# A change to a kernel

A Trainium2 kernel in raw Bass. Each change is traced through the code before it is run; then its result is given, and at the end why.

## The inputs

From the reference program:

~~~python
D_MODEL = 1024
BATCH = 1
SEQ = 2048
DEPTH = 1
DEC_BATCH = 8
DEC_SEQ = 1
PAST_LEN = 16384
PAGE_SIZE = 128
D_A = D_MODEL // 2
D_B = D_MODEL // 2
D_MIX = D_A + D_B
N_POOL = 4
POOL_WINDOWS = (2, 4, 8, 16)
POOL_GC = D_A // N_POOL
POOL_BUF = max(POOL_WINDOWS) - 1
HEAD_DIM = 128
N_HEADS_B = D_B // HEAD_DIM
D_QKV = 3 * D_B
CONV_K = 4
GDN_CHUNK = 64
D_IN = 2 * D_A + D_QKV + D_B + 2 * N_HEADS_B
EPS = 1e-6
kernel_name = 'hybrid_pool_gdn_decoder_step'
_drawn_inputs = setup_inputs
def setup_inputs(seed: int = 0) -> dict:
    key = jax.random.key(seed)
    ks = jax.random.split(key, 20)
    def nrm(k, shape, s):
        return jax.random.normal(k, shape, jnp.float32) * s
    dt = jnp.exp(jax.random.uniform(ks[16], (DEPTH, N_HEADS_B), jnp.float32, math.log(1e-3), math.log(1e-1)))
    return {
        'x_prompt': nrm(ks[0], (BATCH, SEQ, D_MODEL), 1.0),
        'x_sample': nrm(ks[1], (DEC_BATCH, DEC_SEQ, D_MODEL), 1.0),
        'c_prompt': nrm(ks[2], (BATCH, D_MODEL), 1.0),
        'c_sample': nrm(ks[3], (DEC_BATCH, D_MODEL), 1.0),
        'state_pool': nrm(ks[4], (DEPTH, DEC_BATCH, POOL_BUF, D_A), 1.0),
        'state_conv': nrm(ks[5], (DEPTH, DEC_BATCH, CONV_K - 1, D_QKV), 1.0),
        'state_ssm': nrm(ks[6], (DEPTH, DEC_BATCH, N_HEADS_B, HEAD_DIM, HEAD_DIM), 0.05),
        'w_ada': nrm(ks[7], (DEPTH, D_MODEL, 3 * D_MODEL), 0.1 * D_MODEL ** -0.5),
        'b_ada': nrm(ks[8], (DEPTH, 3 * D_MODEL), 0.01),
        'pre_norm_w': 1.0 + nrm(ks[9], (DEPTH, D_MODEL), 0.05),
        'post_norm_w': 1.0 + nrm(ks[10], (DEPTH, D_MODEL), 0.05),
        'w_in': nrm(ks[11], (DEPTH, D_MODEL, D_IN), D_MODEL ** -0.5),
        'conv_w': nrm(ks[12], (DEPTH, CONV_K, D_QKV), CONV_K ** -0.5),
        'pool_w': nrm(ks[13], (DEPTH, N_POOL, POOL_GC, POOL_GC), POOL_GC ** -0.5),
        'pool_scale': 1.0 + nrm(ks[14], (DEPTH, D_A), 0.05),
        'a_log': jnp.log(jax.random.uniform(ks[15], (DEPTH, N_HEADS_B), jnp.float32, 1.0, 16.0)),
        'dt_bias': dt + jnp.log(-jnp.expm1(-dt)),
        'o_norm_w': 1.0 + nrm(ks[17], (DEPTH, HEAD_DIM), 0.05),
        'w_out': nrm(ks[18], (DEPTH, D_MIX, D_MODEL), D_MIX ** -0.5),
    }
def setup_inputs(seed=0):
    import zlib
    import numpy as np
    out = dict(_drawn_inputs(seed))
    spreads = {}
    factors = {'post_norm_w': 8.0, 'pool_scale': 8.0, 'o_norm_w': 8.0}
    for name, (base, spread) in spreads.items():
        noise = np.random.default_rng([zlib.crc32(name.encode()), seed]).standard_normal(out[name].shape)
        drawn = base * np.exp(spread * noise) if base else spread * noise
        out[name] = __import__('jax').numpy.asarray(drawn.astype(out[name].dtype))
    for name, factor in factors.items():
        out[name] = (out[name] * factor).astype(out[name].dtype)
    return out
~~~

## The kernel

This version passes the check below. Parts that the changes do not touch are left out, as marked.

~~~python
from contextlib import ExitStack
import concourse.bass as bass
from concourse import mybir
F32 = mybir.dt.float32
F32R = mybir.dt.float32r
BF16 = mybir.dt.bfloat16
ALU = mybir.AluOpType
ACT = mybir.ActivationFunctionType
AX = mybir.AxisListType
P = 128
DM = 1024
KT = DM // P
SEQ = 2048
BT = 512
NB = SEQ // BT
C = 128
NC = BT // C
H = 4
NQ = 12
# ... lines 20 to 22 left out
NS = 8
NW = 32
OUT = 24
EPS = 1e-6
BS = 32
NBK = P // BS
LEVELS = (32, 64)
NL = len(LEVELS)
# ... lines 31 to 33 left out
PARTS = 8 * (OUT - NQ)
HEAD = 28
# ... lines 36 to 42 stand in the diff
WS = 3
# ... lines 44 to 57 left out
    def __init__(self, sem, per, step=1, credit=None, at=0, turns=1):
        self.sem, self.per, self.step = sem, per, step
        self.credit = per if credit is None else credit
        self.at, self.turns = at, turns
# ... lines 62 to 67 left out
    for sc, q, at in ((r - 1, 0, 0), (r - 2, 3, 3), (r - 1, 1, 2), (r - 1, 2, 4)):
# ... lines 69 to 75 left out
        sc, q = scan_step(r, p)
# ... lines 77 to 89 left out
def pool_after(n):
    if n >= PARTS or n % 8 != 7:
# ... lines 92 to 100 stand in the diff
def absent(kind, it):
    return (kind in FIRST_JOBS and it != 0) or (kind == "xf" if it == NB - 1 else kind in SAMPLE_JOBS)
def psum_jobs(it):
    jobs = []
# ... lines 105 to 121 left out
    for slot, (c, p, sc, q, parts) in enumerate(PLAN):
# ... lines 123 to 141 left out
        if sc is not None:
            jobs += {0: [("ks", sc), ("qs", sc)], 1: [("u", sc)], 2: [("mv", sc), ("su", sc)],
                     3: [("ot", sc)]}[q]
            if sc == NC - 1 and q == 2:
                jobs += [("out", 0), ("out", 1)]
# ... lines 147 to 154 stand in the diff
            jobs.append(("so", 1))
# ... lines 156 to 160 left out
    jobs = [(kind, n) for kind, n in jobs if not absent(kind, it)]
# ... lines 162 to 172 left out
    return jobs, banks
# ... lines 174 to 181 stand in the diff
    out = []
    for slot, (c, p, sc, q, parts) in enumerate(PLAN):
        for n in parts:
            out += {0: ["pg2"], 32: ["pg3"], 64: ["pg4a", "pg4"]}.get(n, [])
        for name, at in SAMPLE_SLOT.items():
# ... lines 187 to 191 left out
    for slot, (c, p, sc, q, parts) in enumerate(PLAN):
        for n in parts:
            out += [f"pj{NQ + n // 8}"] if n < PARTS and n % 8 == 0 else []
        for name, job in (("conv", "silu"), ("gate", "z_tanh")):
# ... lines 196 to 203 left out
    return out
# ... lines 205 to 211 stand in the diff
    ctx = ExitStack()
    with ctx:
        def sb(name, shape, dt=F32):
            return ctx.enter_context(nc.sbuf_tensor(name, shape, dt))
        def over(name, base, offset, shape, dt=F32):
            return nc.alloc_sbuf_tensor_at(name, shape, dt, offset=base + offset)
# ... lines 218 to 220 left out
        def event(name, per, step=1, credit=None):
            return Event(ctx.enter_context(nc.semaphore(name)), per, step, credit)
        def chain(name, per, *steps):
            shared = ctx.enter_context(nc.semaphore(name))
            return [Event(shared, per, at=i, turns=len(steps)) for i in range(len(steps))]
        def sem(name):
            return ctx.enter_context(nc.semaphore(name))
        KB = 1024
# ... lines 229 to 246 left out
        hhi = over("hhi", rd, 0, [P, KT, BT], F32R)
        hlo = over("hlo", rd, 16 * KB, [P, KT, BT], F32R)
        re_ = region("region_e", 40 * KB)
        rf = region("region_f", 4 * KB)
        htmp = over("htmp", rf, 0, [P, 2, BT])
# ... lines 252 to 258 stand in the diff
        spt = over("spt", rw, 0, [2 * NS, WR, BT])
        xb = over("xb", re_, 24 * KB, [P, 4, DM])
        tmpa = sb("tmpa", [P, 2, BT])
        raw = sb("raw", [P, RAW, BT + CK - 1])
        ru = region("region_u", 4224)
# ... lines 264 to 269 stand in the diff
        rp = region("region_p", 4 * KB)
        pooled = over("pooled", rp, 0, [P, 2, BT])
# ... lines 272 to 281 left out
        pair = sb("pair", [2 * NS, NS])
# ... lines 283 to 285 left out
        ident = sb("ident", [P, P])
        upper = sb("upper", [P, P])
        ones = sb("ones", [P, P])
        dmask = sb("dmask", [P, P])
        lmask = sb("lmask", [P, NL, P])
# ... lines 291 to 298 stand in the diff
        ftab = sb("ftab", [P, NG, 16])
# ... lines 300 to 306 left out
        rows9 = [t[0:1 + NS, j] for t in (tmpa, pooled) for j in range(2)]
        ssx = sb("ssx", [P, 4]); rx0 = sb("rx0", [P, 4]); rx = sb("rx", [P, 4])
# ... lines 309 to 315 stand in the diff
        ssb = sb("ssb", [P, 8, NC])
        kk1 = sb("kk1", [P, NC, H]); kk2 = sb("kk2", [P, NC, H]); bb = sb("bb", [P, NC, H]); bke = sb("bke", [P, NC, H])
# ... lines 318 to 324 stand in the diff
        pbuf = over("pbuf", rf, 1152, [P, PB, NG, NS])
        pj = over("pj", rf, 3072, [P, 24, NS])
        gvb = over("gvb", rf, 3840, [P, NS, 2, H])
# ... lines 328 to 330 left out
        kq = over("kq", rg, 1536, [P, NS, H, 2])
        zs, ym = over("zs", rg, 1792, [P, 8, NS]), over("ym", rg, 2048, [P, 8, NS])
        pls = over("pls", rg, 2304, [P, NG, NS])
# ... lines 334 to 339 stand in the diff
        kept = nc.dram_tensor("kept_w", (NW, P, 2 * DM), F32, kind="Internal").ap()
# ... lines 341 to 345 left out
        def spread(e, c):
# ... lines 347 to 353 left out
        PREW, PSC, ONW, NEA, DTB = 0, 8, 12, 13, 17
        acc = [ctx.enter_context(nc.psum_tensor(f"acc{i}", [P, BT], F32)) for i in range(2)]
        ring = [ctx.enter_context(nc.psum_tensor(f"ring{i}", [P, BT], F32)) for i in range(BANKS)]
        def bank(kind, n=0):
            return ring[JOB_BANK[now[0]][JOB_AT[now[0]][kind, n]]]
# ... lines 359 to 363 left out
        def heads(t):
            return t[:, :].rearrange("p (h c) -> p h c", h=H)
        def bc(col, n=C):
# ... lines 367 to 392 left out
        raw_f, hist_in, hist_out = event("raw_f", NQ), event("hist_in", NQ), event("hist_out", NQ)
# ... lines 394 to 401 stand in the diff
        tanh_f, z_f = event("tanh_f", 8), event("z_f", 8)
        u_f, u_in, u_out, u_add, win_f = (event("u_f", 4), event("u_in", 4), event("u_out", 4),
                                          event("u_add", 10), event("win_f", 4))
        pooled_f, ya_f = event("pooled_f", 4), event("ya_f", 4)
        kt_f, d_e = (event(n, NC) for n in ("kt_f", "d_e"))
        rv_f, d_1, d_2, d_b, lt_f, mt_f, y_0, x_0 = (
            event(n, NC) for n in ("rv_f", "d_1", "d_2", "d_b", "lt_f", "mt_f", "y_0", "x_0"))
        sub_f = event("sub_f", SUBS)
        ld_f, lb_f, yx_f = event("ld_f", NBK), event("lb_f", 1), event("yx_f", 2)
# ... lines 411 to 424 left out
        job = {kind: event("job_" + kind, per_job.get(kind, NC)) for kind in dict.fromkeys(k for jobs in JOBS for k, _ in jobs)
               if kind not in FIRST_JOBS}
# ... lines 427 to 430 left out
        s_const, s_prm, s_prm2, s_prm3, s_pre = (sem(n) for n in ("s_const", "s_prm", "s_prm2", "s_prm3", "s_pre"))
        s_cact, s_mod, s_modc, s_rows, s_tr, s_trc, s_row, s_rowc = (sem(n) for n in (
            "s_cact", "s_mod", "s_modc", "s_rows", "s_tr", "s_trc", "s_row", "s_rowc"))
        s_cin, s_ident, s_half, s_htmp, s_gate, gate_out = (sem(n) for n in (
# ... lines 435 to 438 left out
        pool_held, pe_held = sem("pool_held"), sem("pe_held")
# ... lines 440 to 442 left out
        def done(who, step):
            return sample_sem[who], SAMPLE_STEPS[who].index(step) + 1
        def step(who, name):
            assert SAMPLE_STEPS[who][taken[who]] == name, (who, name, SAMPLE_STEPS[who][taken[who]])
            taken[who] += 1
# ... lines 448 to 454 stand in the diff
        def bank_free(eng, it, kind, n=0, *needs):
            assert now[0] == max(it, 0)
            before, late, of = JOB_AT[now[0]][kind, n], False, now[0]
            while True:
                before -= 1
                if before < 0:
                    late, of = True, max(it - 1, 0)
                    before = len(JOBS[of]) - 1
                if JOB_BANK[of][before] == JOB_BANK[now[0]][JOB_AT[now[0]][kind, n]]:
                    break
            needs = list(needs)
            pk, pn = JOBS[of][before]
            if pk == "out":
                pn = 4 * (pn // 2) + 2 + pn % 2
            if pk in SAMPLE_JOBS:
                eng.wait_ge(*sample_reader[pk](pn))
            elif pk in FIRST_JOBS:
                eng.wait_ge(*first_reader[pk](pn))
            elif not (late and it is PROLOGUE):
                needs += [(ev, pn - ev.per if late else pn) for ev in reader[pk]]
            latest = {}
            for ev, m in needs:
                if ev.sem not in latest or ev.rank(m) > latest[ev.sem][0]:
                    latest[ev.sem] = ev.rank(m), ev, m
            for _, ev, m in latest.values():
                eng.wait_ge(*ev(it, m))
        PROLOGUE, LAST = -1, NB - 1
# ... lines 482 to 494 left out
        def _(sp):
# ... lines 496 to 537 left out
                    sp.dma_start(a["y"][it, t], ytok[:, t]).then_inc(y_out.sem, 16)
# ... lines 539 to 544 stand in the diff
                             (vec[:, NEA:NEA + 4], a["a_log"].to_broadcast([P, H])),
                             (vec[:, DTB:DTB + 4], a["dt_bias"].to_broadcast([P, H])),
# ... lines 547 to 652 left out
        def _(act):
# ... lines 654 to 689 left out
            def tile(it, t):
                act.wait_ge(*proj(it, t))
                if t < NQ:
                    act.wait_ge(*conv(it, t - RAW))
                    act.wait_ge(*hist_out(it, t - RAW))
                    nc.scalar.activation(raw[:, t % RAW, CK - 1:], acc[t % 2][:], ACT.Copy).then_inc(raw_f.sem, 1)
                else:
                    kind, n = tile_kind(t)
                    if kind == "z":
                        if n == 0:
                            act.wait_ge(*job["ss"](it, 7))
                            act.wait_ge(*job["ss"](it, 6))
                        act.wait_ge(*z_f(it, n - 2))
                        nc.scalar.activation(tmpa[:, n % 2], acc[t % 2][:], ACT.Tanh, scale=0.5).then_inc(tanh_f.sem, 1)
# ... lines 704 to 709 stand in the diff
            def split_cols(cols):
                nc.scalar.activation(yhi[:, 4:8, cols], y32[:, 4:8, cols], ACT.Copy).then_inc(yhi_f.sem, 1)
            def split_y(it, m):
                act.wait_ge(*ya_f(it, m))
# ... lines 714 to 867 left out
        def front_xn(dve, it, tiles=range(4)):
# ... lines 869 to 871 left out
        def front_lo(dve, it, m):
            dve.wait_ge(*h_hi(it, m))
            nc.vector.tensor_tensor(hlo[:, m], htmp[:, m % 2], hhi[:, m].bitcast(F32), ALU.subtract).then_inc(h_lo.sem, 1)
# ... lines 875 to 881 stand in the diff
            nc.vector.memset(st[:], 0.0)
# ... lines 883 to 892 left out
            for hf in range(2):
# ... lines 894 to 896 left out
                for e in range(2):
                    dve.wait_ge(s_tr, 2 * hf + 2)
                    of = slice(8 * e + 4 * hf, 8 * e + 4 * hf + 4)
                    col = 36 * e
# ... lines 901 to 911 left out
                        row_copy(2)
# ... lines 913 to 921 stand in the diff
            dve.wait_ge(*done("pe", "hs"))
# ... lines 923 to 925 left out
            nc.vector.tensor_tensor(hs[:], hs[:], mod[:, 0:8, 1:1 + NS], ALU.add).then_inc(*step("dve", "h"))
            dve.wait_ge(*done("dve", "h"))
# ... lines 928 to 936 stand in the diff
                dve.wait_ge(s_prm3, 32)
                nc.vector.tensor_tensor(grow[:, cols], grow[:, cols], bank("ada", m)[0:1 + NS, :], ALU.add).then_inc(s_trc, 1)
# ... lines 939 to 982 left out
                nc.vector.tensor_tensor(md(c), heads(bank("gb", c)), bc(gcs[:, 0, c]), ALU.subtract).then_inc(d_1.sem, 1)
# ... lines 984 to 1064 left out
                nc.vector.tensor_copy(ys[:, hf * BT:(hf + 1) * BT], bank("so", hf)[0:NS, :]).then_inc(*step("dve", f"ys{hf}"))
            def sample_slot(it, slot):
                def s(name):
                    return step("dve", name)
                def after(name, who="dve"):
                    dve.wait_ge(*done(who, name))
                if slot == SAMPLE_SLOT["spread"]:
                    after("sb0", "pe")
                    nc.vector.tensor_copy(gvb[:].rearrange("p s a h -> p (s a h)"), bank("sb")[:, 0:64]).then_inc(*s("gvb"))
# ... lines 1074 to 1079 left out
                    nc.vector.tensor_tensor(ct[:], pj[:, 0:NQ], taps(CK - 1), ALU.mult).then_inc(*s("cv0"))
# ... lines 1081 to 1085 left out
                if slot == SAMPLE_SLOT["square"]:
                    after("silu", "act")
                    nc.vector.tensor_tensor(sqs[:, 0:8], cs[:, 0:8], cs[:, 0:8], ALU.mult).then_inc(*s("sq0"))
                    nc.vector.tensor_tensor(sqs[:, 8:12], cs[:, 0:4], cs[:, 4:8], ALU.mult).then_inc(*s("sq1"))
# ... lines 1090 to 1102 stand in the diff
                if slot == SAMPLE_SLOT["delta"]:
                    after("rk", "pool")
# ... lines 1105 to 1107 left out
                    nc.vector.tensor_tensor(dl[:, 0], dl[:, 0], rk[:, 1], ALU.mult).then_inc(*s("d2"))
                    after("d2")
                    nc.vector.tensor_tensor(dl[:, 0], cs[:, 8:12], dl[:, 0], ALU.subtract).then_inc(*s("d3"))
                    after("d3")
                    nc.vector.tensor_tensor(dl[:, 0], dl[:, 0], be, ALU.mult).then_inc(*s("d4"))
                    after("d4")
                    nc.vector.tensor_tensor(dps, dl[:, 0], rk[:, 1], ALU.mult).then_inc(*s("d5"))
                    after("d5")
                    nc.vector.tensor_tensor(dl[:, 0], dps, sst[:, 8:12], ALU.mult).then_inc(*s("o0"))
                    after("o0")
                    nc.vector.tensor_tensor(dl[:, 1], dl[:, 1], dl[:, 0], ALU.add).then_inc(*s("o1"))
                    after("o1")
# ... lines 1120 to 1126 stand in the diff
                                            ALU.mult).then_inc(*s("ms0"))
# ... lines 1128 to 1157 left out
                        nc.vector.scalar_tensor_tensor(out=ym[:, g], in0=bank("spl")[:, g * NS:(g + 1) * NS],
                                                       scalar=vec[:, PSC + g:PSC + g + 1], in1=zs[:, 4 + g], op0=ALU.mult,
                                                       op1=ALU.mult).then_inc(*s("yma" if g == 3 else f"ym{g}"))
# ... lines 1161 to 1166 left out
                def s(name):
                    return step("dve", name)
# ... lines 1169 to 1184 left out
                nc.vector.tensor_tensor(ssm[:, m], ssm[:, m], heads(bank("sop", m)), ALU.add).then_inc(*s(f"sn{m}"))
            def gated(it, t):
                zmul(it, t)
                g = tile_kind(t)[1] - 4
                if g >= 0:
                    dve.wait_ge(*job["pool"](it, g))
                    dve.wait_ge(*z_f(it, 4 + g))
                    nc.vector.scalar_tensor_tensor(out=y32[:, g], in0=bank("pool", g)[:], scalar=vec[:, PSC + g:PSC + g + 1],
                                                   in1=y32[:, g], op0=ALU.mult, op1=ALU.mult).then_inc(ya_f.sem, 1)
# ... lines 1194 to 1206 stand in the diff
                        dve.wait_ge(*g_sp(it, -1))
                        nc.vector.tensor_tensor(ga[:], bank("gt")[:, 0:32].rearrange("p (c e) -> p c e", c=NC)[:, :, 4:8],
# ... lines 1209 to 1213 left out
                    if t == GATES + 2:
                        dve.wait_ge(*g_l(it, 0))
                        dve.wait_ge(*g_y(it, 0))
                        nc.vector.scalar_tensor_tensor(out=gsp[:], in0=ga[:], scalar=0.0, in1=gl1[:], op0=ALU.max,
                                                       op1=ALU.add).then_inc(g_sp.sem, 1)
# ... lines 1219 to 1234 stand in the diff
                        decay(it, c)
                    if t == SUMS + 3:
                        dve.wait_ge(*ss_ev(it, 3))
# ... lines 1238 to 1252 left out
                    if last:
# ... lines 1254 to 1256 left out
                            nc.vector.tensor_tensor(g8[:, 1], bank("sg")[0:NS, 4:8], vec[0:NS, DTB:DTB + 4], ALU.add
                                                    ).then_inc(*step("dve", "g_a"))
                        if t == 5:
                            dve.wait_ge(*done("act", "g_ln"))
                            nc.vector.tensor_scalar(g8[:, 6], g8[:, 0], 0.5, 0.5, ALU.mult, ALU.add).then_inc(*step("dve", "g_beta"))
                            nc.vector.scalar_tensor_tensor(out=g8[:, 3], in0=g8[:, 1], scalar=0.0, in1=g8[:, 2], op0=ALU.max,
                                                           op1=ALU.add).then_inc(*step("dve", "g_sp"))
                            dve.wait_ge(*done("dve", "g_sp"))
                            nc.vector.tensor_tensor(g8[:, 4], g8[:, 3], vec[0:NS, NEA:NEA + 4], ALU.mult
# ... lines 1266 to 1271 stand in the diff
                                                        ident[0:NS, 0:NS].unsqueeze(2).to_broadcast([NS, NS, H]), ALU.mult
                                                        ).then_inc(*step("dve", f"g_d{e}"))
                dve.wait_ge(*b_f(it, 0))
# ... lines 1275 to 1443 left out
        def _(pool):
# ... lines 1445 to 1467 left out
            def u_tile(it, t):
                g = tile_kind(t)[1]
                u = ubuf[:, g % 2]
                pool.wait_ge(*pooled_f(it, g - 2))
# ... lines 1472 to 1477 stand in the diff
                pool.wait_ge(*u_f(it, g))
                held(pool)
                nc.gpsimd.tensor_copy(uhist[:, g], u[:, BT:BT + PB]).then_inc(u_out.sem, 1)
                src, base = u, g * (g + 1) // 2
                for s in range(g + 1):
# ... lines 1483 to 1492 left out
                    nc.gpsimd.tensor_tensor(dst[:, lo:], src[:, lo:], src[:, lo - (1 << s):BT + PB - (1 << s)],
                                            ALU.add).then_inc(u_add.sem, 1)
                    src = dst
                pool.wait_ge(*u_add(it, base + g))
# ... lines 1497 to 1503 stand in the diff
                for t in range(NQ):
                    split_lo(it, t)
                pool.wait_ge(*ss_ev(it, 7))
# ... lines 1507 to 1515 left out
                for slot, (c, p, sc, q, parts) in enumerate(PLAN):
# ... lines 1517 to 1527 left out
                    for n in parts:
                        if n % 8 == 7 and tile_kind(NQ + n // 8)[0] == "u":
# ... lines 1530 to 1535 stand in the diff
                        pool.wait_ge(*done("dve", "sst1"))
                        pool.wait_ge(*done("pool", "half"))
# ... lines 1538 to 1566 left out
        def _(pe):
# ... lines 1568 to 1629 left out
            def tile(it, t, part=None):
                hi, lo, w = hhi, hlo, wsl[:, slot(it, t)]
                ks = range(KT) if part is None else range(part, part + 1)
                for k in ks:
                    if k == 0:
                        if it:
                            pe.wait_ge(*weights_in(it, t))
                        tile_reader(pe, it, t)
                    if not it and k % (KT // 2) == 0:
                        pe.wait_ge(*split_done(t, 2 * k // KT))
                    if t == 0:
                        pe.wait_ge(*h_lo(it, k - 8))
                    nc.tensor.matmul(acc[t % 2][:], w[:, 0, k], hi[:, k], start=(k == 0), stop=False)
                    nc.tensor.matmul(acc[t % 2][:], w[:, 0, k], lo[:, k], start=False, stop=False)
                    last = nc.tensor.matmul(acc[t % 2][:], w[:, 1, k], hi[:, k], start=False, stop=(k == KT - 1))
                if ks[-1] == KT - 1:
                    last.then_inc(proj.sem, 1)
# ... lines 1647 to 1674 left out
            def four(it, kind, i, left, right, *needs, n=C, rows=slice(0, P)):
                bank_free(pe, it, kind, i, *needs)
                if rows != slice(0, P):
                    pe.nop().then_inc(pe_held, 1)
                for h in range(H):
                    last = nc.tensor.matmul(bank(kind, i)[rows, h * n:(h + 1) * n], left(h), right(h), start=True, stop=True)
                last.then_inc(job[kind].sem, 1)
# ... lines 1682 to 1691 left out
                    nc.tensor.matmul(bank("sp", t)[0:2 * NS, 0:P], hs2[:, k], w[:, 0, k], start=(k == 0), stop=False)
                    last = nc.tensor.matmul(bank("sp", t)[0:NS, 0:P], hs2[:, k, 0:NS], w[:, 1, k], start=False, stop=(k == KT - 1))
# ... lines 1694 to 1700 left out
                    last = nc.tensor.matmul(bank("sc", g)[:, j * NS:(j + 1) * NS], spt[:, g % WR, j * P:(j + 1) * P], pair[:],
                                            start=True, stop=True)
# ... lines 1703 to 1718 left out
            def sample_slot(it, slot):
# ... lines 1720 to 1724 left out
                    nc.tensor.matmul(bank("sb")[:, 0:64], ones[0:NS, :], gdg[:].rearrange("p s e -> p (s e)"), start=True,
                                     stop=True).then_inc(*step("pe", "sb0"))
                if slot == SAMPLE_SLOT["sums"]:
                    bank_free(pe, it, "s2")
# ... lines 1729 to 1741 stand in the diff
                    pe.wait_ge(*done("dve", "d5"))
                    nc.tensor.transpose(bank("dt")[0:32, 0:P], kq[:, :, :, 0].rearrange("p s h -> p (s h)"), ident[:])
# ... lines 1744 to 1747 left out
                    nc.tensor.matmul(bank("son")[:, 0:32], ones[:], dl[:, 3].rearrange("p h s -> p (h s)"), start=True,
                                     stop=True).then_inc(*step("pe", "son0"))
# ... lines 1750 to 1753 left out
                        last = nc.tensor.matmul(bank("spl")[:, g * NS:(g + 1) * NS], poolw[:, g], pls[:, g], start=True, stop=True)
# ... lines 1755 to 1759 left out
                    last = nc.tensor.matmul(bank("sop", m)[:, h * P:(h + 1) * P], krow[:, m * H + h], drow[:, 1], start=True,
                                            stop=True)
                last.then_inc(*step("pe", f"sop{m}"))
            def block_of(it, last=False):
                enter(it)
                for t in range(NQ):
                    if last:
                        if t == 0:
                            pe.wait_ge(*done("dve", "hl"))
                            pe.wait_ge(s_pre, 4)
                        sample_tile(it, t)
                    if it == 0 and t == 0:
# ... lines 1772 to 1796 stand in the diff
                        bank_free(pe, it, "ss", t - SUMS, (sq, t - SUMS))
                        for c in range(NC):
                            mm = nc.tensor.matmul(bank("ss", t - SUMS)[:, c:c + 1], tmpa[:, (t - SUMS) % 2, c * C:(c + 1) * C],
                                                    ones[:, 0:1], start=True, stop=True)
                        mm.then_inc(job["ss"].sem, 1)
                    if last and t == 2:
                        bank_free(pe, it, "sg")
                        for k in range(KT):
# ... lines 1805 to 1811 stand in the diff
                if it == 0:
                    gate_rows_of(0)
                    gate_rows_of(1)
                for slot, (c, p, sc, q, parts) in enumerate(PLAN):
# ... lines 1816 to 1826 left out
                    if c is not None:
# ... lines 1828 to 1831 left out
                        elif p % 2:
# ... lines 1833 to 1837 left out
                            else:
                                four(it, "w", i, lambda h: lt[0:sz, c, h, sz:], lambda h: xv[0:sz, h, 0:sz], x_ready, n=sz,
                                     rows=slice(sz, P))
# ... lines 1841 to 1892 left out
def layouts(i):
# ... lines 1894 to 1906 left out
    for s in LEVELS[:-1]:
# ... lines 1908 to 1916 stand in the diff
        "w_ada": f("w_ada")[0].reshape(KT, P, 6, BT).transpose(2, 1, 0, 3)[[0, 2, 1, 3, 4, 5]],
# ... lines 1918 to 1966 left out
~~~

## The check

Each version is built for the chip and then run in the instruction-level simulator with its race detector on. The run must end, and the outputs must be finite and agree with the reference within bounds. A version can fail by a data race, a semaphore race, a deadlock, NaN or inf, wrong values, a read of memory that it has not written, or a refusal by the build. The simulator fills memory that was never written with NaN and refuses most reads of bytes that still belong to an earlier tile.

## Change 1, to the kernel above

~~~diff
--- before.py
+++ after.py
@@ -36,7 +36,7 @@
 LAST_PART = NC * NPREP + 3
 FRONT = (NC - 1) * NPREP - 1
 XN_FROM = FRONT + 3
-GATES = 1
+GATES = 0
 SUMS = 2
 RAW = 3
 BANKS = 6
@@ -92,9 +92,9 @@
         return None
     kind, z = TILES[n // 8]
     return z - 4 if kind == "z" and z >= 4 else None
-SAMPLE_SLOT = {"spread": 0, "conv": 1, "square": 2, "sums": 4, "root": 5, "delta": 6, "rows": 8, "mean": 8, "joined": 22, "gate": 22, "pool": 22,
+SAMPLE_SLOT = {"spread": 0, "conv": 1, "square": 2, "state": 3, "kvcopy": 3, "sums": 4, "root": 5, "delta": 6, "rows": 8, "mean": 8, "joined": 22, "gate": 22, "pool": 22,
                "pooled": 23, "mixed": 23}
-SAMPLE_JOBS = ("sp", "sc", "so", "sg", "sb", "s2", "kv", "dt", "son", "spl", "sgt", "sop")
+SAMPLE_JOBS = ("sp", "sc", "so", "sg", "sb", "s2", "kv", "kvt", "dt", "son", "spl", "sgt", "sop")
 FIRST_JOBS = ("ada", "grow")
 GATE_ROW = {1: 0, 2: 1}
 GROW_AT = {4: 0, 5: 1}
@@ -147,8 +147,8 @@
             if sc == NC - 1 and q == 3:
                 jobs += [("so", 0), ("sp", OUT), ("sp", OUT + 1)]
         jobs += [("grow", GROW_AT[slot])] if slot in GROW_AT else []
-        jobs += {"joined": [("sc", OUT // 4 - 1)], "spread": [("sb", 0)], "sums": [("s2", 0), ("kv", 0)], "rows": [("dt", 0), ("son", 0)], "pooled": [("spl", 0)]}.get(
-            next((n for n, at in SAMPLE_SLOT.items() if at == slot and n in ("spread", "joined", "sums", "rows", "pooled")), None), [])
+        jobs += {"joined": [("sc", OUT // 4 - 1)], "spread": [("sb", 0)], "state": [("kv", 0)], "sums": [("s2", 0), ("kvt", 0)], "rows": [("dt", 0), ("son", 0)], "pooled": [("spl", 0)]}.get(
+            next((n for n, at in SAMPLE_SLOT.items() if at == slot and n in ("spread", "joined", "state", "sums", "rows", "pooled")), None), [])
     for m in range(8):
         jobs.append(("xf", m))
         if m == 4:
@@ -174,8 +174,8 @@
 JOBS, JOB_BANK = zip(*(psum_jobs(it) for it in range(NB)))
 JOB_AT = [{job: n for n, job in enumerate(jobs)} for jobs in JOBS]
 def sample_plan_steps():
-    steps = {"spread": ["gvb"], "conv": ["cv0", "cv1", "cv2", "cv3", "cv4", "cv5", "cv6"], "square": ["sq0", "sq1", "kq0", "kq1"],
-             "root": ["sst0", "sst1", "d0", "d1"], "delta": ["d2", "d3", "d4", "d5", "o0", "o1", "o2"],
+    steps = {"spread": ["gvb"], "conv": ["cv0", "cv1", "cv2", "cv3", "cv4", "cv5", "cv6"], "square": ["sq0", "sq1", "kq0", "kq1", "km"],
+             "kvcopy": ["kvr"], "root": ["sst0", "sst1", "d0", "d1"], "delta": ["d2", "d3", "d4", "d5", "o0", "o1", "o2"],
              "mean": ["drow", "ms0", "ms1", "ms2"], "gate": ["zs", "on", "ymb"],
              "pool": [f"pl{i}" for i in range(9)], "mixed": ["ym0", "ym1", "ym2", "yma", "yh", "yl"],
              "joined": ["pg5a", "pg5"]}
@@ -205,7 +205,7 @@
 SAMPLE_STEPS = {
     "pe": ["hs"] + [f"{kind}{n}" for kind, n in JOBS[-1] if kind in SAMPLE_JOBS and kind != "so"],
     "act": ["x_sq"] + sample_act_steps() + ["y_sq"],
-    "pool": ["rx0", "rx", "half", "rk", "rstd", "ry0", "ry"],
+    "pool": ["rx0", "rx", "clear", "half", "rk", "rstd", "ry0", "ry"],
     "dve": (["xn", "h0", "h", "hh", "hl"] + ["g_a", "pg0", "g_beta", "g_sp", "g_g", "pg1", "g_d0", "g_d1"] + sample_plan_steps() + sample_out_steps() + ["ys1", "yn", "yr"]),
 }
 def layer_kernel(nc, a):
@@ -252,7 +252,7 @@
         rg = region("region_g", 4 * KB)
         cacc = over("cacc", rg, 0, [P, 2, BT])
         rh = region("region_h", 2 * KB)
-        gsb = over("gsb", rh, 0, [8, BT])
+        gsb = over("gsb", rh, 0, [16, BT])
         wsl = over("wsl", re_, 0, [P, WS, 2, KT, P], F32R)
         rw = region("region_w", 6 * KB)
         wraw = over("wraw", rw, 0, [P, WR, KT // 2, P])
@@ -264,6 +264,8 @@
         ubuf = over("ubuf", ru, 0, [P, 2, BT + PB])
         xt = over("xt", ru, 0, [P, BS, HW])
         ld = over("ld", ru, 2 * KB, [P, NC * H, BS])
+        km = over("km", ru, 0, [P, NS * H, 16])
+        kvr = over("kvr", ru, 2 * KB, [16, H, P])
         rv_ = region("region_v", 4224)
         win = over("win", rv_, 0, [P, 2, BT + PB])
         stmp = over("stmp", rv_, 0, [P, 144])
@@ -291,8 +293,9 @@
         gpw = sb("gpw", [P, DM])
         poolw = sb("poolw", [P, NG, P])
         wgr = sb("wgr", [P, KT, 8])
-        wgh = sb("wgh", [P, KT, 8], F32R)
-        wgl = sb("wgl", [P, KT, 8], F32R)
+        wg2 = sb("wg2", [P, KT, 16], F32R)
+        gsel = sb("gsel", [48, 8])
+        gpick = sb("gpick", [48, NC], F32R)
         cw = sb("cw", [P, NQ, CK])
         vec = sb("vec", [P, 64])
         bada = sb("bada", [P, 16])
@@ -309,7 +312,7 @@
         ssy = sb("ssy", [P, 4, 2]); ry0 = sb("ry0", [P, 4]); ry = sb("ry", [P, 4])
         half = sb("half", [P, 16]); mhalf = sb("mhalf", [P, 16])
         ga = sb("ga", [P, NC, H]); gab = sb("gab", [P, NC, H]); gl1 = sb("gl1", [P, NC, H])
-        gsp = sb("gsp", [P, NC, H]); gg = sb("gg", [P, NC, H])
+        gsp = sb("gsp", [P, NC, H]); gg = sb("gg", [P, 3, NC, H])
         btt = sb("btt", [P, NC, H]); beta = sb("beta", [P, NC, H])
         gcs = sb("gcs", [P, 2, NC, H]); eg = sb("eg", [P, 2, NC, H])
         gd = sb("gd", [P, NC, H]); ekg = sb("ekg", [P, NC, H])
@@ -318,7 +321,7 @@
         sk0 = sb("sk0", [P, NC, H]); sk = sb("sk", [P, NC, H]); odb = sb("odb", [P, NC, H])
         oss = sb("oss", [P, H]); on0 = sb("on0", [P, H]); on = sb("on", [P, H])
         hs = sb("hs", [P, KT, NS])
-        g8, gdg, s8 = sb("g8", [NS, 8, H]), sb("gdg", [NS, NS, 2 * H]), sb("s8", [NS, 8])
+        g8, s8 = sb("g8", [NS, 8, H]), sb("s8", [NS, 8])
         xrow = gpw[0:NS, :]
         ssm = over("ssm", re_, 24 * KB, [P, NS, H, P])
         cbuf = over("cbuf", rf, 0, [P, CK - 1, NQ, NS])
@@ -334,6 +337,9 @@
         rk = over("rk", rg, 2432, [P, 2, H, NS])
         dl = over("dl", rg, 2688, [P, 4, H, NS])
         spw = over("spw", rg, 3200, [P, NS * H])
+        grow4 = over("grow4", rh, 0, [48, H, C], F32R)
+        gsum = over("gsum", rp, 0, [48, C], F32R)
+        gdg = over("gdg", rh, KB, [NS, NS, 2 * H])
         drow = over("drow", rh, 0, [NS * H, 2, P])
         krow = over("krow", rd, 0, [NS * H, NS * H, P])
         xs, gr8, ys = (over(n, rd, (16 + 4 * j) * KB, [NS, DM]) for j, n in enumerate(("xs", "gr8", "ys")))
@@ -394,8 +400,8 @@
         conv_a, conv, silu = event("conv_a", 3 * NQ), event("conv", NQ), event("silu", NQ)
         sq = event("sq", 8)
         ss_ev = event("ss_ev", 8)
-        g_c, g_y, g_b, g_sp, g_g, gc_f, g_d, k_1, k_2, b_f, bke_f = chain(
-            "dve_factors", 1, "g_c", "g_y", "g_b", "g_sp", "g_g", "gc_f", "g_d", "k_1", "k_2", "b_f", "bke_f")
+        g_c, g_y, g_b, g_sp, g_g, g_h, g_r, g_x, gc_f, g_d, k_1, k_2, b_f, bke_f = chain(
+            "dve_factors", 1, "g_c", "g_y", "g_b", "g_sp", "g_g", "g_h", "g_r", "g_x", "gc_f", "g_d", "k_1", "k_2", "b_f", "bke_f")
         g_t, g_ab, g_e, g_l, g_eg, g_ekg = chain("act_factors", 1, "g_t", "g_ab", "g_e", "g_l", "g_eg", "g_ekg")
         sk_0, sk_f, odb_0, ry_f, ftab_f = chain(
             "pool_factors", 1, "sk_0", "sk_f", "odb_0", "ry_f", "ftab_f")
@@ -448,7 +454,7 @@
             return sample_sem[who], 1
         sample_reader = {"so": lambda n: done("dve", f"ys{n}"), "sp": lambda n: done("act", f"pj{n}"), "sc": lambda n: done("dve", f"pg{n}"), "sg": lambda n: done("dve", "g_a"),
                          "sb": lambda n: done("dve", "gvb"), "s2": lambda n: done("dve", "sst1"),
-                         "kv": lambda n: done("dve", "d1"), "dt": lambda n: done("dve", "drow"),
+                         "kv": lambda n: done("dve", "kvr"), "kvt": lambda n: done("dve", "d1"), "dt": lambda n: done("dve", "drow"),
                          "son": lambda n: done("dve", "ms0"), "spl": lambda n: done("dve", "yma"),
                          "sop": lambda n: done("dve", f"sn{n}")}
         first_reader = {"ada": lambda n: (s_trc, 2 * n + 1), "grow": lambda n: (s_rowc, n + 1)}
@@ -539,6 +545,7 @@
             for n in range(WR):
                 raw_half(n)
             modulation(3)
+            sp.dma_start(gsel[:], a["gsel"]).then_inc(s_const, 16)
             for dst, src in ((upper, a["upper"]), (dmask, a["dmask"]), (lmask, a["lmask"])):
                 sp.dma_start(dst[:], src).then_inc(s_const, 16)
             for dst, src in ((vec[:, PSC:PSC + 4], a["pool_scale"]), (vec[:, ONW:ONW + 1], a["o_norm"]),
@@ -704,6 +711,8 @@
                     else:
                         act.wait_ge(*pooled_f(it, n - 2))
                         act.wait_ge(*u_out(it, n - 2))
+                        if it is LAST and n == 0:
+                            act.wait_ge(*done("pe", "kvt0"))
                         if n == 0:
                             act.wait_ge(*yx_f(it, 0))
                         nc.scalar.activation(ubuf[:, n % 2, PB:], acc[t % 2][:], ACT.Copy).then_inc(u_f.sem, 1)
@@ -875,7 +884,7 @@
         @block.vector
         def _(dve):
             enter(PROLOGUE)
-            for ev in (hist_in, hist_out, conv_a, conv, ss_ev, g_c, g_y, g_sp, g_g, g_b, gc_f, g_d, k_1, k_2, b_f, bke_f, z_f, pooled_f, ya_f,
+            for ev in (hist_in, hist_out, conv_a, conv, ss_ev, g_c, g_y, g_sp, g_g, g_b, g_h, g_r, g_x, gc_f, g_d, k_1, k_2, b_f, bke_f, z_f, pooled_f, ya_f,
                        rv_f, d_1, d_2, d_b, lt_f, mt_f, y_0, x_0, lb_f, sub_f, yx_f, y_l, x_l, w_f, r_f, ao_f, ve_f, s_f, o_f, o_n, o_s, yb_f,
                        ylo_f, ytok_f, ry_0, yr_f):
                 dve.nop().then_inc(ev.sem, ev.per)
@@ -913,9 +922,11 @@
             dve.wait_ge(*done("pool", "rx"))
             nc.vector.tensor_scalar(xrow, xrow, s8[:, 2:3], None, ALU.mult).then_inc(*step("dve", "xn"))
             dve.wait_ge(s_prm2, 144)
-            nc.vector.tensor_copy(wgh[:], wgr[:]).then_inc(s_pre, 1)
+            nc.vector.tensor_copy(wg2[:, :, 0:8], wgr[:]).then_inc(s_pre, 1)
             dve.wait_ge(s_pre, 2)
-            nc.vector.tensor_tensor(wgl[:], wgr[:], wgh[:].bitcast(F32), ALU.subtract).then_inc(s_pre, 1)
+            nc.vector.tensor_tensor(wg2[:, :, 8:16], wgr[:], wg2[:, :, 0:8].bitcast(F32), ALU.subtract).then_inc(s_pre, 1)
+            dve.wait_ge(s_ident, 16)
+            nc.vector.tensor_tensor(pair[:], ident[0:2 * NS, 0:NS], ident[0:2 * NS, NS:2 * NS], ALU.add).then_inc(s_pre, 1)
             dve.wait_ge(s_cact, 2)
             nc.vector.tensor_scalar(vec[:, NEA:NEA + 4], vec[:, NEA:NEA + 4], -1.0, None, ALU.mult)
             nc.vector.tensor_scalar(vec[:, PSC:PSC + 5], vec[:, PSC:PSC + 5], 0.5, None, ALU.mult)
@@ -928,9 +939,8 @@
             nc.vector.tensor_copy(hs2[:, :, 0:NS], hs[:]).then_inc(*step("dve", "hh"))
             dve.wait_ge(*done("dve", "hh"))
             nc.vector.tensor_tensor(hs2[:, :, NS:], hs[:], hs2[:, :, 0:NS].bitcast(F32), ALU.subtract).then_inc(*step("dve", "hl"))
-            dve.wait_ge(s_const, 48)
-            dve.wait_ge(s_ident, 16)
-            nc.vector.tensor_tensor(pair[:], ident[0:2 * NS, 0:NS], ident[0:2 * NS, NS:2 * NS], ALU.add).then_inc(s_pre, 1)
+            dve.wait_ge(s_const, 64)
+            nc.vector.tensor_copy(gpick[:], gsel[:, 0:NC]).then_inc(s_pre, 1)
             def gate_row(m):
                 cols = slice(m * BT, (m + 1) * BT)
                 dve.wait_ge(s_gate, m + 1)
@@ -1090,13 +1100,21 @@
                     for e in range(2):
                         nc.vector.tensor_copy(kq[:, :, :, e].rearrange("p s h -> p h s"), cs[:, 4 * e:4 * e + 4]
                                               ).then_inc(*s(f"kq{e}"))
+                    after("clear", "pool")
+                    after("kq1")
+                    own = km[:].rearrange("p (g n) c -> p g (n c)", g=H).rearrange("p g (x e) -> p g x e", e=2)[:, :, 0:64:9]
+                    nc.vector.tensor_copy(own, kq[:].rearrange("p s h e -> p (s h) e").rearrange("p (g n) e -> p g n e", g=H)
+                                          ).then_inc(*s("km"))
+                if slot == SAMPLE_SLOT["kvcopy"]:
+                    after("kv0", "pe")
+                    nc.vector.tensor_copy(kvr[:], heads(bank("kv"))[0:16]).then_inc(*s("kvr"))
                 if slot == SAMPLE_SLOT["root"]:
                     after("s20", "pe")
                     nc.vector.tensor_scalar(sst[:, 0:8], bank("s2")[:, 0:64].rearrange("p (t s) -> p t s", t=8), EPS, None,
                                             ALU.add).then_inc(*s("sst0"))
                     nc.vector.tensor_copy(sst[:, 8:12].rearrange("p t s -> p (t s)"), bank("s2")[:, 64:96]).then_inc(*s("sst1"))
-                    after("kv0", "pe")
-                    t0, t1 = (bank("kv")[:, 0:64].rearrange("p (s h e) -> p e h s", s=NS, h=H)[:, e] for e in range(2))
+                    after("kvt0", "pe")
+                    t0, t1 = (bank("kvt")[:, 0:64].rearrange("p (s h e) -> p e h s", s=NS, h=H)[:, e] for e in range(2))
                     eg_ = gvb[:, :, 1].rearrange("p s h -> p h s")
                     nc.vector.tensor_tensor(dl[:, 0], t0, eg_, ALU.mult).then_inc(*s("d0"))
                     nc.vector.tensor_tensor(dl[:, 1], t1, eg_, ALU.mult).then_inc(*s("d1"))
@@ -1120,7 +1138,7 @@
                     nc.vector.tensor_tensor(dl[:, 3], dl[:, 1], dl[:, 1], ALU.mult).then_inc(*s("o2"))
                 if slot == SAMPLE_SLOT["mean"]:
                     after("dt0", "pe")
-                    dve.wait_ge(*job["gt"](it, 0))
+                    dve.wait_ge(*job["gb"](it, NC - 1))
                     nc.vector.tensor_copy(drow[:].rearrange("p a c -> p (a c)"), bank("dt")[0:32, 0:256]).then_inc(*s("drow"))
                     after("son0", "pe")
                     nc.vector.tensor_scalar(rk[:, 0], bank("son")[:, 0:32].rearrange("p (h s) -> p h s", h=H), 1.0 / P, None,
@@ -1194,13 +1212,31 @@
             def block_of(it, last=False):
                 enter(it)
                 for t in range(NQ):
+                    if t == GATES + 3:
+                        dve.wait_ge(*job["gc"](it, 0))
+                        dve.wait_ge(*job["gb"](it, -1))
+                        dve.wait_ge(*job["pool"](it, -1))
+                        nc.vector.tensor_copy(gsum[:], bank("gc")[0:48, C:2 * C]).then_inc(g_h.sem, 1)
+                        dve.wait_ge(*g_h(it, 0))
+                        nc.vector.tensor_tensor(gsum[32:48], bank("gc")[32:48, C:2 * C], gsum[32:48].bitcast(F32),
+                                                ALU.subtract).then_inc(g_r.sem, 1)
+                        dve.wait_ge(*g_r(it, 0))
+                        nc.vector.tensor_tensor(grow4[:], gsum[:].bitcast(F32).unsqueeze(1).to_broadcast([48, H, C]),
+                                                gsel[:, 4:8].unsqueeze(2).to_broadcast([48, H, C]),
+                                                ALU.mult).then_inc(g_x.sem, 1)
+                        dve.wait_ge(*g_eg(it, -1))
+                        dve.wait_ge(*d_1(it, -1))
+                        nc.vector.tensor_copy(gcs[:].rearrange("p a c h -> p (a c h)"), bank("gc")[:, 0:32]).then_inc(gc_f.sem, 1)
+                        dve.wait_ge(*gc_f(it, 0))
+                        dve.wait_ge(*g_ekg(it, -1))
+                        nc.vector.tensor_tensor(gd[:], gcs[:, 1], gcs[:, 0], ALU.subtract).then_inc(g_d.sem, 1)
                     if t == 8:
                         blocks(it)
                     convolve(it, t)
                     if t == GATES:
                         dve.wait_ge(*job["gates"](it, 0))
-                        dve.wait_ge(*job["gt"](it, -1))
-                        nc.vector.tensor_copy(gsb[:], bank("gates")[0:8, :]).then_inc(g_c.sem, 1)
+                        dve.wait_ge(*job["gb"](it, -1))
+                        nc.vector.tensor_copy(gsb[:], bank("gates")[0:16, :]).then_inc(g_c.sem, 1)
                     if t == GATES + 1:
                         dve.wait_ge(*job["gt"](it, 0))
                         dve.wait_ge(*g_t(it, 0))
@@ -1219,16 +1255,9 @@
                         dve.wait_ge(*g_sp(it, 0))
                         dve.wait_ge(*job["gc"](it, -1))
                         dve.wait_ge(*job["gb"](it, -1))
-                        nc.vector.tensor_tensor(gg[:], gsp[:], vec[:, NEA:NEA + 4].unsqueeze(1).to_broadcast([P, NC, H]),
+                        nc.vector.tensor_tensor(gg[:], gsp[:].unsqueeze(1).to_broadcast([P, 3, NC, H]),
+                                                vec[:, NEA:NEA + 4].unsqueeze(1).unsqueeze(1).to_broadcast([P, 3, NC, H]),
                                                 ALU.mult).then_inc(g_g.sem, 1)
-                    if t == GATES + 3:
-                        dve.wait_ge(*job["gc"](it, 0))
-                        dve.wait_ge(*g_eg(it, -1))
-                        dve.wait_ge(*d_1(it, -1))
-                        nc.vector.tensor_copy(gcs[:].rearrange("p a c h -> p (a c h)"), bank("gc")[:, 0:32]).then_inc(gc_f.sem, 1)
-                        dve.wait_ge(*gc_f(it, 0))
-                        dve.wait_ge(*g_ekg(it, -1))
-                        nc.vector.tensor_tensor(gd[:], gcs[:, 1], gcs[:, 0], ALU.subtract).then_inc(g_d.sem, 1)
                     if SUMS <= t < SUMS + 8:
                         stat(it, t - SUMS)
                     for c in GB_AT.get(t, ()):
@@ -1266,6 +1295,7 @@
                                                     ).then_inc(*step("dve", "g_g"))
                         if t == 10:
                             dve.wait_ge(*done("act", "g_eg"))
+                            dve.wait_ge(*job["gb"](it, NC - 1))
                             for e, row in enumerate((6, 5)):
                                 nc.vector.tensor_tensor(gdg[:, :, e * H:(e + 1) * H],
                                                         g8[:, row].unsqueeze(1).to_broadcast([NS, NS, H]),
@@ -1472,6 +1502,8 @@
                 pool.wait_ge(*u_out(it, g - 2))
                 if g == 0:
                     pool.wait_ge(*yx_f(it, 0))
+                if it is LAST and g == 0:
+                    pool.wait_ge(*done("pe", "kvt0"))
                 held(pool)
                 nc.gpsimd.tensor_copy(u[:, 0:PB], uhist[:, g]).then_inc(u_in.sem, 1)
                 pool.wait_ge(*u_in(it, g))
@@ -1497,7 +1529,7 @@
                 pool.wait_ge(*ftab_f(it, -1))
                 nc.gpsimd.tensor_tensor(src[:, PB:PB + 16], src[:, PB:PB + 16], ftab[:, g], ALU.mult).then_inc(win_f.sem, 1)
             pool.wait_ge(s_prm2, 144)
-            pool.wait_ge(s_const, 48)
+            pool.wait_ge(s_const, 64)
             pool.wait_ge(s_pre, 1)
             def block_of(it, last=False):
                 enter(it)
@@ -1530,6 +1562,9 @@
                             u_tile(it, NQ + n // 8)
                     if slot == FRONT + 2 and not last:
                         front_rx(pool, it)
+                    if last and slot == 0:
+                        pool.wait_ge(*yx_f(it, 0))
+                        nc.gpsimd.memset(km[:], 0.0).then_inc(*step("pool", "clear"))
                     if last and slot == SAMPLE_SLOT["root"]:
                         pool.wait_ge(*silu(it, NQ - 1))
                         nc.gpsimd.memset(spw[:], -0.5).then_inc(*step("pool", "half"))
@@ -1729,13 +1764,19 @@
                     pe.wait_ge(*done("dve", "sq1"))
                     nc.tensor.matmul(bank("s2")[:, 0:96], ones[:], sqs[:].rearrange("p t s -> p (t s)"), start=True,
                                      stop=True).then_inc(*step("pe", "s20"))
+                    bank_free(pe, it, "kvt")
+                    pe.wait_ge(*done("dve", "kvr"))
+                    for g in range(H):
+                        last = nc.tensor.transpose(bank("kvt")[:, g * 16:(g + 1) * 16], kvr[:, g], ident[0:16, 0:16])
+                    last.then_inc(*step("pe", "kvt0"))
+                if slot == SAMPLE_SLOT["state"]:
                     bank_free(pe, it, "kv")
-                    pe.wait_ge(*done("dve", "kq1"))
+                    pe.wait_ge(*done("dve", "km"))
                     pe.wait_ge(sm_ssm, 16)
-                    for s in range(NS):
-                        for h in range(H):
-                            col = 2 * (s * H + h)
-                            last = nc.tensor.matmul(bank("kv")[:, col:col + 2], ssm[:, s, h], kq[:, s, h], start=True, stop=True)
+                    for n in range(NS * H):
+                        g, j = divmod(n, NS)
+                        last = nc.tensor.matmul(bank("kv")[0:16, g * P:(g + 1) * P], km[:, n], ssm[:, n // H, n % H],
+                                                start=(j == 0), stop=(j == NS - 1))
                     last.then_inc(*step("pe", "kv0"))
                 if slot == SAMPLE_SLOT["rows"]:
                     bank_free(pe, it, "dt")
@@ -1772,25 +1813,28 @@
                         first_tiles()
                     elif it or t > 1:
                         tile(it, t)
-                    if it == 0 and t == 2:
-                        pe.wait_ge(s_const, 48)
+                    if it == 0 and t == GATES + 1:
+                        pe.wait_ge(s_const, 64)
+                        pe.wait_ge(s_pre, 4)
                     if t == GATES:
                         bank_free(pe, it, "gates")
                         for k in range(KT):
-                            nc.tensor.matmul(bank("gates")[0:8, :], wgh[:, k], hhi[:, k], start=(k == 0), stop=False)
-                            nc.tensor.matmul(bank("gates")[0:8, :], wgh[:, k], hlo[:, k], start=False, stop=False)
-                            mm = nc.tensor.matmul(bank("gates")[0:8, :], wgl[:, k], hhi[:, k], start=False,
-                                                    stop=(k == KT - 1))
+                            nc.tensor.matmul(bank("gates")[0:16, :], wg2[:, k], hhi[:, k], start=(k == 0), stop=False)
+                            mm = nc.tensor.matmul(bank("gates")[0:16, :], wg2[:, k], hlo[:, k], start=False,
+                                                  stop=(k == KT - 1))
                         mm.then_inc(job["gates"].sem, 1)
                     if t == GATES + 1:
                         bank_free(pe, it, "gt", 0, (g_c, 0))
                         pe.nop().then_inc(pe_held, 1)
                         for c in range(NC):
-                            mm = nc.tensor.transpose(bank("gt")[:, c * 8:(c + 1) * 8], gsb[:, c * C:(c + 1) * C], ident[0:8, 0:8])
+                            mm = nc.tensor.matmul(bank("gt")[:, c * 8:(c + 1) * 8], gsb[:, c * C:(c + 1) * C], pair[:],
+                                                  start=True, stop=True)
                         mm.then_inc(job["gt"].sem, 1)
                     if t == GATES + 3:
                         bank_free(pe, it, "gc", 0, (g_g, 0))
-                        g16 = gg[:].rearrange("p c h -> p (c h)")
+                        g16 = gg[:, 0].rearrange("p c h -> p (c h)")
+                        nc.tensor.matmul(bank("gc")[0:48, C:2 * C], gg[:].rearrange("p e c h -> p (e c h)"), upper[:],
+                                         start=True, stop=True)
                         nc.tensor.matmul(bank("gc")[:, 0:16], upper[:], g16, start=True, stop=True)
                         nc.tensor.matmul(bank("gc")[:, 16:32], ones[:], g16, start=True, stop=True).then_inc(job["gc"].sem, 1)
                     if SUMS <= t < SUMS + 8:
@@ -1805,7 +1849,12 @@
                             mm = nc.tensor.matmul(bank("sg")[0:NS, 0:8], hs[:, k], wgr[:, k], start=(k == 0), stop=(k == KT - 1))
                         mm.then_inc(*step("pe", "sg0"))
                     for c in GB_AT.get(t, ()):
-                        four(it, "gb", c, lambda h: gg[:, c, h:h + 1].to_broadcast([P, C]), lambda h: upper[:], (g_g, 0))
+                        if it == 0 and c == 0:
+                            pe.wait_ge(s_pre, 5)
+                        bank_free(pe, it, "gb", c, (g_x, 0))
+                        pe.nop().then_inc(pe_held, 1)
+                        nc.tensor.matmul(bank("gb", c)[:], gpick[:, c:c + 1].to_broadcast([48, P]),
+                                         grow4[:].rearrange("p h c -> p (h c)"), start=True, stop=True).then_inc(job["gb"].sem, 1)
                     for c in KK_AT.get(t, ()):
                         s = slice(c * C, (c + 1) * C)
                         four(it, "kk", c, lambda h: cq[:, h, s], lambda h: cq[:, h, s], (silu, 3))
@@ -1908,9 +1957,12 @@
         lm.append((j[:, None] // (2 * s) == j[None, :] // (2 * s)) & (j[:, None] // s > j[None, :] // s))
     cnt = np.minimum(np.arange(16)[None] + 1, 2 << np.arange(NG)[:, None])
     ftab = (2 << np.arange(NG))[:, None] / cnt
+    pick = np.tile(np.concatenate([np.eye(NC).repeat(H, 0), np.tile(np.eye(H), (NC, 1))], 1), (3, 1)).astype(np.float32)
+    pick[16:32] = 0.0
     return {
         "x": x,
         "epar": (j[:, None] % BS // HW == np.arange(2)[None]).astype(np.float32),
+        "gsel": pick,
         "c_all": np.concatenate([f("c_prompt"), f("c_sample")]).T.reshape(KT, P, 1 + NS).transpose(1, 0, 2),
         "w": np.concatenate([tiles(np.concatenate([k, q, v, zb, za, u], 1))[order], w_out]),
         "w_gate": w_in[:, 3072:].reshape(KT, P, 8).transpose(1, 0, 2),
~~~

### Trace

1. Hunks in diff order.
 - `GATES` 1→0. `SAMPLE_SLOT` gains "state" and "kvcopy" at slot 3, and job `kvt` is added.
 - psum jobs: `kv` at slot 3, `s2` and `kvt` at slot 4. Steps: DVE `km`, `kvr`; Pool `clear`.
 - Buffers: `gsb` becomes [16,512]. `km` and `kvr` go into region_u. `wg2`, `gsel` and `gpick` are new, and `gg` becomes [P,3,4,4].
 - `grow4` and `gdg` go into region_h, `gsum` into region_p.
 - The DVE chain gains `g_h`, `g_r`, `g_x`. Reader table: kv→`kvr`, kvt→`d1`.
 - SP adds the gsel DMA on `s_const`. ACT and Pool u0 wait for `kvt0`.
 - DVE: `wg2` is built, `pair` moves earlier, `gpick` is new. The gc block moves to the top of t=3, and the `drow` and `gdg` waits change.
 - PE: gates M=16, `gt` by matmul with `pair`, an extra `gc` product, `gb` as one matmul, `kv` in 16 rows, then transposes.
 - Host: `gsel`.

2. Space. `wg2` is 8·16·4=512 B, equal to the two old 256 B tensors. `gsel` adds 32, `gpick` 16, `gg` 128; `gdg` frees 256. The net is −80 B per partition. region_u is 4224 B: `km` takes 0–2048 and `kvr` 2048–4096. region_h is 2048 B: `grow4` 0–2048, `gdg` 1024–1280, `drow` 0–1024. All fit.

3. Gates arithmetic. `wg2[:, k]` gives rows 0–7 = whi·(hhi+hlo) and rows 8–15 = wlo·(hhi+hlo). `pair` is `ident[0:16,0:8]` plus `ident[0:16,8:16]`, so gsbᵀ·pair adds row r and row 8+r. The output per chunk is [128,8], as before, with a lo·lo term added.

4. Are `wg2` and `pair` ready? The `s_pre` counts on DVE: the wait at 2 follows the copy, so one unit comes from an unprinted increment. Then the lo half makes 3, `pair` 4, `gpick` 5. PE waits 4 before gt at t=1 and 5 before gb(0). Gates now run at t=0, after `first_tiles()`. Its own wait for `wg2` is not printed, nor was it beside gates before. For later blocks `tile(it, 0)` waits h_lo for all eight k, which also covers `hlo`. For block 0 the hlo writes stand ahead of the `wg2` writes on VectorE, so a wait for hlo does not cover `wg2`; the wait that does is likely in `first_tiles()`, which is left out. No new gap is visible.

5. `s_const`: gsel, upper, dmask and lmask give 4·16=64. The DVE, Pool and PE waits shown all moved to 64, the full total, so no partial count can satisfy them.

6. gc and gb values. `gg` column e·16+c·4+h makes PSUM rows 0–47 the cumulative sums. `gsum` holds the rounded sums; rows 32–47 become sum minus rounded. `pick[16:32]=0` removes the middle copy. `grow4[r,h',i]` keeps h'=h and `gpick[r,c]` selects c. So gb[:,h·128+i] = hi+lo for (c,h), the old value split over two F32R pieces. Row 32 is a legal quadrant start, and both SBUF inputs of the `grow4` multiply start at partition 0. The subtract has one PSUM input and one SBUF input at partition 32.

7. Does the 48-row `gc` matmul damage the other columns? Each of the three products is start and stop in one. By the Trainium skill's PSUM page `first_mm` clears bits, not data, so columns 128–255 survive.

8. Same-engine reads: `g_h` is waited before the subtract, `g_r` before the multiply, `gc_f` before `gd`. The program order g_g (t=2), g_h, g_r, g_x, gc_f, g_d (t=3) equals the chain order, and the credit list includes the three new events. The gc bank is read by g_h and g_r before gc_f, so a release on gc_f or any later one covers them.

9. region_h. At t=0 gsb waits `job["gb"](it,-1)`, so the old `grow4` is read. grow4 is written after `job["gc"](it,0)`; gc follows the gt matmuls on PE, and matmuls complete in order, so gsb is free. `gdg` at t=10 and `drow` both wait gb(NC-1). Could the t=10 wait hang? `GB_AT` is left out, but DVE's `blocks(it)` at t=8 works on matrices that the decays produce from gb. A gb issued after that would already block it. region_p: gsum waits pool(it,-1). In block 0 the `rows9` reads ended with the prologue's `s_tr` wait of 4, and DVE itself writes `pooled` later.

10. Moved wait at DVE t=3: does PE reach gc without DVE's later work? PE tile(3) writes acc[1], freed by ACT's raw copy of tile 1, which needs only older conv counts. ss(0) at PE t=2 needs sq(0), from tile 0. gc needs g_g, already issued at DVE t=2. ACT's raw copy of tile 3 waits conv(it,0). No cycle appears. In the last block sg's reader is `g_a`; its bank's next job with six banks should come after gc, though allocation lines are left out.

11. Sample state product. n=0: g=0, j=0. n=17: g=2, j=1. n=31: g=3, j=7. `km[:, n]` is nonzero in columns 2j, 2j+1: the diagonal `0:64:9` takes x=0,9,…,63, eight entries, matching [P,4,8,2] from kq. The kv row 2j+e at columns g·128 holds kqᵀ·ssm. The transpose puts it in column 16g+2j+e = 2n+e, the layout `t0, t1` unpack. Four groups in one bank run one after another, so one group's start cannot break an open group. The zero columns of `km` are cleared by Pool first, and `after("clear","pool")` guards the copy.

12. region_u lifetimes. The clear waits yx_f(it,0), the same event that let u0 overwrite the whole of `xt`. `kvr` overwrites `ld` from DVE, after km, clear and kv0. ubuf's writers on ACT and Pool both wait `kvt0`, by which point PE has read km and kvr; u1 follows u0 on each queue.

13. Can those `kvt0` waits deadlock? kvt0 is at PE slot 4. It needs silu on ACT, clear on Pool at slot 0, km at slot 2, kvr at slot 3. A u0 completed before about slot 4 would stop ACT or Pool too soon. `TILES` and `PLAN` are left out. With 96 parts over about 24 slots, `HEAD` = 28 of them given out at the start, and z tiles ahead of u, u0 ends near part 39, about slot 4 itself. That order is inferred, not printed.

14. Same-slot pairing at slot 3 (kv0 on PE, kvr on DVE) has the shape of sb0/gvb at slot 0. PE step order is kv0, s20, kvt0, matching the jobs. DVE order km, kvr, sst0 matches the step lists.

15. Weighing. No printed line yields a fault. The riskiest new access is `km`/`kvr` over `ubuf`, closed by the yx_f wait before the clear and the two `kvt0` waits. The remaining risk is a hang through the unprinted plan, or a builder rule on the broadcast F32R operand. The forecast is that it passes.

Verdict before the run: it passes the check (chance of passing: 77 in 100).

### Result

The version passed the check. It also gave the right result on a Trainium2 chip.

## Why change 1 passed

A near version failed with a data race:

~~~text
RaceCondition: Single-core race (core 0)
WRITE(km_75) without proper synchronization with prior op READ(xt_73) which is DVE instruction #1084, but this WRITE is only synchronized with DVE instructions through #1083.
Prior Instruction I-4920 : DVE TensorTensor wait:S[sub_f]>=272 out=[dt.float32@stmp_78_set:[[144, 128], [1, 96]]] in=[dt.float32@lb_80_set+768:[[1024, 128], [1, 24], [0, 4]], dt.float32@xt_73_set+396:[[512, 128], [0, 24], [1, 4]]] op=AluOpType.mult  update:S[sub_f]++1
Current Instruction I-6061 :  PL Memset wait:S[pooled_f]>=16 out=[dt.float32@km_75_set:[[512, 128], [1, 512]]] mode=Const constant=0  update:S[sample_pool]++1
~~~

From that version to this one:

~~~diff
--- before.py
+++ after.py
@@ -1564,5 +1564,5 @@
                         front_rx(pool, it)
                     if last and slot == 0:
-                        pool.wait_ge(*pooled_f(it, -1))
+                        pool.wait_ge(*yx_f(it, 0))
                         nc.gpsimd.memset(km[:], 0.0).then_inc(*step("pool", "clear"))
                     if last and slot == SAMPLE_SLOT["root"]:
~~~

The new buffers lie over live ones. `km = over("km", ru, 0, ...)` starts at the same byte as `xt` and `ubuf`, and Pool clears it at slot 0 of the last block, soon after the substitution has read `xt`. The line that keeps this right is `pool.wait_ge(*yx_f(it, 0))` before `nc.gpsimd.memset(km[:], 0.0)`. The same event already guarded the other overwriters of `xt`, which are Pool's `u[:, 0:PB]` copy and ACT's `ubuf` copy for tile 0.

The near version waited on `pooled_f(it, -1)`. With 4 per block and a credit of 4, that is 4 + 3·4 = 16, the message's `S[pooled_f]>=16`. It covers only the earlier blocks' pooling. The message names the unordered pair: DVE read I-4920 (#1084) of `xt_73`, which waits on `sub_f`, against Pool Memset I-6061, with DVE ordered only through #1083. The read is likely one of the last block's own substitution products, since their code is left out.

The rule comes from the code and the message. Overlaid buffers need the new writer to wait on an event that follows the old buffer's last read by another compute engine. Further on, `done("pe", "kvt0")` on ACT and Pool keeps the first u tile from overwriting `km` and `kvr`.

The trace in hindsight. The forecast was right. Step 12 decided it: it named the clear's wait on yx_f(it,0) as what frees `xt`, exactly the line the near version lacked. Recounted: −80 B net, 4·16=64 on `s_const`, 2048 B each for `km` and `kvr`, column 16g+2j+e=2n+e.

Steps resting on left-out lines or a guess: 4 (`first_tiles()` and one `s_pre` increment), 9 (`GB_AT`, the `rows9` readers), 10 (bank allocation), 12 (the readers of `ld`) and 13 ("u0 ends near part 39"). The pass settles the hang doubts of steps 9, 10 and 13, and the broadcast F32R operand is accepted. The chip run gave the right result. That shows no failure there, but it does not prove every ordering.

To carry over. When a new buffer is laid over a region that older tiles still use, check that its first write, even a clear, waits on an event that follows the last read of the old tile in the same block. Where the old tile is read again in the same block ahead of that write, as `xt` is here, a count that covers only earlier blocks is not enough.
